# A change to a kernel

A Trainium2 kernel in raw Bass. Each change is traced through the code before it is run; then its result is given, and at the end why.

## The inputs

From the reference program:

~~~python
D_MODEL = 1024
BATCH = 1
SEQ = 512
DEPTH = 2
HEAD_DIM = 64
N_GROUP_HEADS = 4
GROUP_WIDTH = N_GROUP_HEADS * HEAD_DIM
MIX_WIDTH = 4 * GROUP_WIDTH
MLA_Q_RANK = 256
MLA_KV_RANK = 128
MLA_NOPE = 64
MLA_ROPE = 32
MLA_V = 64
SWA_KV_HEADS = 2
SWA_WINDOW = 128
IDX_HEADS = 8
IDX_DIM = 32
DSA_TOPK = 256
FOX_HEADS = 4
D_FF = 4 * D_MODEL
ROPE_THETA = 10000.0
Q_BLOCK = 128
EPS = 1e-6
IN_SPLITS = (
    MLA_Q_RANK, MLA_KV_RANK, MLA_ROPE,
    GROUP_WIDTH, SWA_KV_HEADS * HEAD_DIM, SWA_KV_HEADS * HEAD_DIM,
    GROUP_WIDTH, GROUP_WIDTH, GROUP_WIDTH, IDX_HEADS * IDX_DIM, IDX_DIM, IDX_HEADS,
    GROUP_WIDTH, GROUP_WIDTH, GROUP_WIDTH, FOX_HEADS,
)
IN_WIDTH = sum(IN_SPLITS)
DEPTH_2 = 1
DN_HEADS = 8
DN_DK = 128
DN_DV = 128
DN_QK_WIDTH = DN_HEADS * DN_DK
DN_WIDTH = DN_HEADS * DN_DV
CONV_K = 4
CHUNK = 64
DIL_CONFIGS = ((128, 1), (512, 4), (2048, 16))
HEADS_PER_GROUP = 4
ATTN_HEADS = HEADS_PER_GROUP * len(DIL_CONFIGS)
ATTN_HEAD_DIM = 64
def setup_inputs(seed=0):
    out = dict(first_inputs(seed))
    for name, value in second_inputs(seed + 1).items():
        if name != "x":
            out[name + "_2"] = value
    return out
def setup_inputs(seed=0):
    import zlib
    import numpy as np
    out = dict(_drawn_inputs(seed))
    spreads = {}
    factors = {'mla_q_norm': 8.0,
     'mla_kv_norm': 5.834,
     'swa_sinks': 8.0,
     'fox_b_f': 2.816,
     'norm_w_2': 6.739,
     'ada_b_2': 7.878,
     'a_log_2': 2.984,
     'dn_norm_w_2': 8.0,
     'final_norm_w_2': 2.79}
    for name, (base, spread) in spreads.items():
        noise = np.random.default_rng([zlib.crc32(name.encode()), seed]).standard_normal(out[name].shape)
        drawn = base * np.exp(spread * noise) if base else spread * noise
        out[name] = __import__('jax').numpy.asarray(drawn.astype(out[name].dtype))
    for name, factor in factors.items():
        out[name] = (out[name] * factor).astype(out[name].dtype)
    return out
~~~

## The kernel

This version passes the check below. Parts that the changes do not touch are left out, as marked.

~~~python
import itertools
from contextlib import ExitStack, contextmanager
import numpy as np
import concourse.bass as bass
from concourse import mybir
F32 = mybir.dt.float32
F32R = mybir.dt.float32r
BF16 = mybir.dt.bfloat16
ACT = mybir.ActivationFunctionType
ALU = mybir.AluOpType
AX_X = mybir.AxisListType.X
P = 128
S = 512
# ... lines 14 to 34 left out
QA, KA, BQ, BK, CQ, CK, QI, KI, DQ, DK = 0, 4, 8, 10, 12, 14, 16, 18, 19, 21
N_TURNED = 23
N_ROTATED = DQ
MLA_DIM = 96
# ... lines 39 to 45 left out
        self.eng, self.sem, self.n = eng, sem, 0
# ... lines 47 to 51 left out
    for _ in range(n):
        pe.matmul(bank[:, 0:P], ident_half[:], ident_half[:], start=True, stop=True)
class WeightRing:
    def __init__(self, nc, ctx):
# ... lines 56 to 59 left out
        self.split = ctx.enter_context(nc.semaphore("weights_split"))
# ... lines 61 to 118 left out
        sems = [ctx.enter_context(nc.semaphore(n)) for n in names.split()]
        yield sems
        clear(nc, sems)
class Part:
    def __init__(self, nc, ctx):
        self.nc, self.ctx, self.block, self.made = nc, ctx, None, []
    def sems(self, prefix, names):
# ... lines 126 to 150 left out
def opening(part, nc, sb, psum, weights, x, operand, small, a):
# ... lines 152 to 167 left out
    with ExitStack() as ctx:
# ... lines 169 to 174 left out
        sems, block = part.sems("opening", TAIL_SEMS + " filled cleared masked formed gains_landed vectors_landed others_landed "
# ... lines 176 to 296 left out
TAIL_SEMS = ("gain_landed tile_done summed gated squared totalled rooted renormed squared_again rooted_again scaled turned "
             "high_rows low_rows tail_own")
class Norm:
    def __init__(self, psum, x, weights, ident, eps, small, work, operand, sems, again=None, ident_half=None):
        self.ident_half = ident_half
        self.SLOTS, self.TURNS = work.shape[1] - 1, 2
        self.psum, self.x, self.weights, self.ident, self.eps = psum, x, weights, ident, eps
# ... lines 304 to 366 left out
    def bank(self, t, b):
        return self.psum[:, 2 * (t % self.TURNS) + b, :].rearrange("p (k c) -> p k c", k=4)
    def turn(self, pe, t):
        pe.wait_ge(self.scaled, t + 1)
        if t >= self.TURNS:
            pe.wait_ge(self.high_rows, 2 * (t - 1))
            pe.wait_ge(self.low_rows, 2 * (t - 1))
        for b in range(2):
            for k in range(4):
                mm = pe.transpose(self.bank(t, b)[:, k, :], self.rows[:, t % self.SLOTS, (4 * b + k) * P:(4 * b + k + 1) * P],
                                  self.ident[:])
            mm.then_inc(self.turned, 1)
# ... lines 379 to 403 left out
        psum, weights = self.psum, self.weights
# ... lines 405 to 411 left out
        psum, weights = self.psum, self.weights
# ... lines 413 to 511 left out
def attention(block, psum, jobs, stores, ident, ident_half, probs, probs_t, stats, sems, besides=None, ready={},
              freed=None, turns_ready=(), values_ready=(), held=None, fill=None):
    (scored, found, shifted, powered, inverted, normed, turned, copied_act, copied_dve, valued, stored, stored_low,
     dve_own, besides_done, sink_shifted, sink_powered) = sems
# ... lines 516 to 519 left out
    TB, OUT = 4, 6
# ... lines 521 to 524 left out
    def _(pe):
# ... lines 526 to 540 left out
        def turn(p):
            for j in (2 * p, 2 * p + 1):
                pe.wait_ge(normed, j + 1)
                if p:
                    if split_copies and j % 2:
                        pe.wait_ge(copied_dve, p)
                    elif split_copies:
                        pe.wait_ge(copied_act, p)
                    else:
                        pe.wait_ge(copied_act, j - 1)
                for b in range(jobs[j].width // P):
                    mm = pe.transpose(psum[:, TB + j % 2, b * P:(b + 1) * P],
                                      probs[:, j % PB, b * P:(b + 1) * P], ident[:])
                mm.then_inc(turned, 1)
# ... lines 555 to 594 left out
        own = Chain(dve, dve_own)
# ... lines 596 to 714 left out
ATTENTION_SEMS = ("scored found shifted powered inverted normed turned copied_act copied_dve valued stored stored_low "
                  "dve_own besides_done sink_shifted sink_powered")
def product_by_tokens(pe, psum, bank, weights, lhs, n_items, chunks, written=None, k=0):
# ... lines 718 to 729 left out
def product_by_channels(pe, psum, banks, weights, pair, chunks, written=None, ready=(), between=None):
# ... lines 731 to 736 left out
        for h, bank in enumerate(banks):
# ... lines 738 to 756 left out
class OutputProducts:
# ... lines 758 to 760 left out
        self.per_half, self.weights, self.lhs, self.psum, self.x = per_half, weights, lhs, psum, x
# ... lines 762 to 792 left out
    def bank(self, c, t):
        return self.psum[:, 2 + t % 2 if c else t, :].rearrange("p (k c) -> p k c", k=4)
    def turn(self, pe, c, t):
        n = T * c + t
        pe.wait_ge(self.scaled, n + 1)
        if c:
            pe.wait_ge(self.low_rows, T if t < 2 else T + t - 1)
        for k in range(4):
            mm = pe.transpose(self.bank(c, t)[:, k, :], self.scaled_rows[:, n % self.SLOTS, k * P:(k + 1) * P], self.ident[:])
        mm.then_inc(self.turned, 1)
# ... lines 803 to 837 left out
        out, high = (self.operand[:, 4 * c:4 * c + 4, j, t * P:(t + 1) * P] for j in (1, 0))
# ... lines 839 to 928 left out
def layers(nc, psum, x, operand, weights, consts, vectors, plans, small, besides_last, a, first, opened, begin):
    ident, ones, causal, (ident_half, causal_half, window), gate_forms, eps = consts
    all_gains, all_sinks, all_forget_bias = vectors
    table_rows = nc.inline_tensor(tables(), name="position_tables")
    for l, (_, n_out, n_down) in enumerate(plans):
        lay = ExitStack()
        def sb(name, shape, ctx=lay, dtype=F32):
            return ctx.enter_context(nc.sbuf_tensor(f"{name}_{l}", shape, dtype))
# ... lines 937 to 940 left out
        with opened if l == 0 else ExitStack() as whole:
            layer = first if l == 0 else whole.enter_context(part(nc))
            with ExitStack() as mix:
# ... lines 944 to 953 left out
                with ExitStack() as ctx:
                    n_selected, held, scores_ready, turns_ready, values_ready, picked = front(
# ... lines 956 to 963 left out
                with ExitStack() as ctx:
# ... lines 965 to 967 left out
                    sems = layer.sems(f"mix_{l}", ATTENTION_SEMS)
                    scored, powered, stored_low = sems[0], sems[3], sems[11]
# ... lines 970 to 1031 left out
    def __init__(self, psum, weights, turned_x, hidden, n, work, start, sems, summed=None):
        self.summed = summed
        self.psum, self.weights, self.turned_x, self.hidden, self.n, self.start = psum, weights, turned_x, hidden, n, start
        flat = work[:].rearrange("p r d -> p (r d)").rearrange("p (b s) -> p b s", s=S)
        self.relu, self.square = flat[:, 0:self.B], flat[:, self.B:2 * self.B]
        self.rectified, self.squared, self.rounded, self.low = sems
# ... lines 1038 to 1079 left out
def mlp(part, prefix, output, psum, x, weights, operand, hidden, n, work, per_half, ident, ident_half, eps, small, gain_row,
# ... lines 1081 to 1089 left out
    sems, block, input_ready = part.sems(prefix, names), part.block, (output.low_rows, 2 * T)
    rectified_1, squared_1, high_1, low_1, summed_1, masked = sems[n_tail:n_tail + 6]
    rectified, squares_done, high, low, biases_landed, rows_ready, columns_ready, bias_own = sems[-8:]
# ... lines 1093 to 1096 left out
        _, masks = besides[0]
# ... lines 1098 to 1193 left out
ROPED = (KI, QI, QI + 1)
SWAPPED = (BK, BQ, BQ + 1, CQ, CQ + 1, CK, CK + 1)
PAIR_TILES = ((KI, BK), (QI, QI + 1), (BQ, BQ + 1), (CQ, CQ + 1), (CK, CK + 1), (DQ, DQ + 1), (DK, DK + 1))
PAIR_COLS = (("ki", "ki", "ki", "ki", "bk"), ("qi",), ("bq",), ("cq_",), ("ck_",), ("dq",), ("dk",))
TOKEN_COLS = dict(A=("cv", "w"), B=("cq", "ckv", "kr", "f"), C=("bv", "dv"))
# ... lines 1199 to 1205 stand in the diff
    ang = np.arange(S, dtype=np.float32)[:, None] * freq[None, :]
    cos, sin = np.cos(ang).astype(np.float32).T, np.sin(ang).astype(np.float32).T
    found = np.zeros((P, TABLE_W), np.float32)
    for i, (size, step) in enumerate(((64, 1), (32, 2))):
        for r in range(P):
# ... lines 1211 to 1218 stand in the diff
        return tuple(rows(win, k, kk, COL[n], COL[n] + SPLITS[n]) for n in names)
    items, ends = [], []
    for kind, which in FRONT:
        if kind == "pair":
            items += [part(PAIR_COLS[which], k, KD // 2) for k in (0, KD // 2)]
        elif kind == "tokens":
# ... lines 1225 to 1231 left out
FRONT_ORDER = (
    "dense dense dense rope dense dense rope dense "
    "dense burst dense burst dense burst pick dense burst pick dense burst pick dense burst pick "
    "dense pick pick dense pick pick dense pick dense latent dense latent latent pick dense latent pick dense latent pick dense latent "
    "pick dense latent pick dense latent pick dense turn_q pick pick dense turn_q pick dense dense").split()
PICKS = 4
def front(part, prefix, psum, weights, operand, turned, values, lat, gates, chosen, gains, forget_bias, gate_forms, small, ident, ident_half, causal,
          table, table_rows, latent_t, gate_work, best, select, begin=None):
    base = weights.taken
    order = FRONT_ORDER
    count, step_of = select
    HEADS, DIM, B = 8, 32, 6
# ... lines 1244 to 1250 stand in the diff
    flat_lat = lat[:].rearrange("p t c -> p (t c)")
    w0 = tok("w")
    n_ring = len(SWAPPED)
    KR_TMP = 2
    def rectified_row(j, w):
        i = j % B
        return gate_work[:, i, 0:w] if i < 3 else flat_lat[:, (i - 3) * S:(i - 3) * S + w]
    def q_tmp(h):
        return flat_lat[64:96, (h % 3) * S:(h % 3 + 1) * S]
    def keys_rope(h):
        return turned[64:96, KA + h, :]
# ... lines 1262 to 1277 stand in the diff
    def steps():
        slot, d = 0, 0
        for kind, which in FRONT:
            n = {"pair": 2, "uq": 1, "ukv": 1}.get(kind) or (2 if which == "A" else 4)
            for i in range(n):
                yield kind, which, i, i == n - 1, slot, d
                d += 1
            slot += {"pair": 1, "uq": 2, "ukv": 2, "tokens": 0}[kind]
    @block.sync
    def _(sp):
        if begin is not None:
            weights.send(sp, base + 1)
            sp.wait_ge(*begin[0])
        sp.dma_start(table[:], table_rows[:]).then_inc(table_landed, 16)
        def dense():
            n_swaps = 0
            for kind, which, i, last, slot, d in steps():
                weights.send(sp, base + d + 1)
                if kind == "pair" and last:
                    for h, tile in enumerate(PAIR_TILES[which]):
                        if tile in SWAPPED:
                            r, n_swaps = n_swaps, n_swaps + 1
                            sp.wait_ge(raw_stored, 2 * slot + h + 1)
                            if r >= 4:
                                sp.wait_ge(roped_pool, r - 3)
# ... lines 1303 to 1322 stand in the diff
                if kind == "pair":
                    if i == 0:
                        free(slot)
                    for h in range(2):
                        for kk in range(KD // 2):
                            k = i * (KD // 2) + kk
                            mm = product(pe, psum[:, 2 * (slot % 2) + h, :], [w[j][:, kk, h * P:(h + 1) * P] for j in (0, 1)],
                                         [operand[:, k, j, :] for j in (0, 1)], start=(k == 0), stop=(k == KD - 1))
# ... lines 1331 to 1337 stand in the diff
                        for t in range(T):
                            if k == 0 and which == "B":
                                pe.wait_ge(rectified, 3 * HEADS - T + t + 1)
                            tile = slice(t * P, (t + 1) * P)
                            mm = product(pe, psum[:, 4 + t, 0:width], [operand[:, k, j, tile] for j in (0, 1)],
                                         [w[j][:, kk, :] for j in (0, 1)], start=(k == 0), stop=(k == KD - 1))
                elif kind == "uq":
                    for s in range(2):
                        free(slot + s)
# ... lines 1347 to 1352 left out
                else:
                    for s in range(2):
                        free(slot + s)
                        for hh in range(2):
                            h = 2 * s + hh
                            product(pe, psum[0:MLA_NOPE, 2 * ((slot + s) % 2) + hh, :],
                                    [w[j][:, 0, P * h:P * h + MLA_NOPE] for j in (0, 1)],
                                    [latent_t[:, 2, j, :] for j in (0, 1)], start=True, stop=True)
                    pe.wait_ge(gate_read, 1)
                    by_head = [w[j][:, 0, :].rearrange("p (h a c) -> p h a c", h=4, a=2)[:, :, 1, :] for j in (0, 1)]
                    for t in range(T):
                        tile = slice(t * P, (t + 1) * P)
                        mm = product(pe, psum[:, 4 + t // 2, 256 * (t % 2):256 * (t % 2 + 1)],
# ... lines 1366 to 1380 stand in the diff
                if b == 0:
                    pe.wait_ge(roped_dve, len(ROPED))
                    pe.wait_ge(tokens_stored, T)
                for r in range(4):
                    if b:
                        pe.wait_ge(rectified, 4 * (b - 1) + r + 1)
                    pe.matmul(psum[:, 4 + r, 0:(t + 1) * P],
                              turned[DIM * r:DIM * (r + 1), QI + b % 2, t * P:(t + 1) * P],
                              turned[DIM * r:DIM * (r + 1), KI, 0:(t + 1) * P], start=True, stop=True).then_inc(scored, 1)
                yield
        def latent():
# ... lines 1392 to 1394 left out
            pe.wait_ge(scaled, 2 * T)
            for k in range(3):
                for t in range(T):
                    mm = pe.transpose(psum[:, 4 + k, t * P:(t + 1) * P], lat[:, t, k * P:(k + 1) * P], ident[:])
                mm.then_inc(turned_rows, 1)
            for t in range(T):
                mm = pe.transpose(psum[0:MLA_DIM, 7, t * P:(t + 1) * P], lat[:, t, QW + 64:QW + KW + 32], ident[:])
            mm.then_inc(turned_rows, 1)
            yield
            pe.wait_ge(repeated, 1)
            pe.wait_ge(low, 1)
# ... lines 1406 to 1429 stand in the diff
            for kind, which, i, last, slot, d in steps():
                if d < n_dense - 1:
                    weights.high(act, base + d)
                if last:
                    act.wait_ge(weights.items_done, base + d + 1)
                if kind == "pair" and last:
                    for h, tile in enumerate(PAIR_TILES[which]):
                        act.activation(turned[:, tile, :], psum[:, 2 * (slot % 2) + h, :], ACT.Copy).then_inc(raw_stored, 1)
                elif kind == "tokens" and last:
                    if which == "B":
                        act.wait_ge(weighed, 3 * HEADS)
                    for t in range(T if which != "C" else T // 2):
                        out = {"A": values[:, t, 0:264], "B": lat[:, t, :], "C": values[:, t, 264:V_MLA]}[which]
                        act.activation(out, psum[:, 4 + t, 0:out.shape[1]], ACT.Copy).then_inc(tokens_stored, 1)
                elif kind == "uq":
                    act.wait_ge(roped_pool, n_ring)
                    for h in range(4):
# ... lines 1447 to 1453 stand in the diff
                    for b in range(2):
                        act.activation(values[:, 2 * b:2 * b + 2, V_MLA:V_MLA + 256],
                                       psum[:, 4 + b, :].rearrange("p (t c) -> p t c", t=2), ACT.Copy).then_inc(values_stored, 1)
                yield
        def burst():
            for b in range(6):
                t = 1 + b // 2
                for r in range(4):
                    j = 4 * b + r
                    act.wait_ge(scored, j + 1)
                    if j >= B:
                        act.wait_ge(weighed, j - B + 1)
                    act.activation(rectified_row(j, (t + 1) * P), psum[:, 4 + r, 0:(t + 1) * P],
                                   ACT.Relu).then_inc(rectified, 1)
                yield
        def latent():
            act.wait_ge(tokens_stored, 2 * T)
            act.wait_ge(weighed, 3 * HEADS)
            for t in range(T):
                o = t * (QW + KW)
                act.activation(junk[:, o:o + QW], lat[:, t, 0:QW], ACT.Square, accum_out=ss[:, t:t + 1]).then_inc(squared, 1)
                act.activation(junk[:, o + QW:o + QW + KW], lat[:, t, QW:QW + KW], ACT.Square,
                               accum_out=ss[:, 4 + t:5 + t]).then_inc(squared, 1)
            yield
            act.wait_ge(mean_ready, 2)
            act.activation(root, ms, ACT.Sqrt).then_inc(root_ready, 1)
            yield
            yield
            for k in range(3):
# ... lines 1483 to 1489 stand in the diff
            act.activation(gate_work[:, 1, :], gate_work[:, 1, :], ACT.Exp, scale=-1.0).then_inc(gate_exp, 1)
            yield
            act.wait_ge(gate_arg, 1)
            act.activation(gate_work[:, 1, :], gate_work[:, 1, :], ACT.Ln).then_inc(gate_log, 1)
            yield
            yield
        held["act"] = dense()
        woven(order[:-1], "dense", dense=held["act"], burst=burst(), latent=latent())
    @block.vector
    def _(dve):
        own = Chain(dve, dve_own)
        def dense():
            for kind, which, i, last, slot, d in steps():
                if d < n_dense - 1:
                    weights.low(dve, base + d)
                if kind == "tokens" and which == "C" and last:
                    dve.wait_ge(weights.items_done, base + d + 1)
                    for t in range(T // 2, T):
# ... lines 1508 to 1526 stand in the diff
                t = 1 + b // 2
                w = (t + 1) * P
                for r in range(4):
                    j = 4 * b + r
                    h = j % HEADS
                    dve.wait_ge(rectified, j + 1)
                    before = causal[:, S - w:S] if h == 0 else chosen[:, t - 1, 0:w]
                    dve.scalar_tensor_tensor(out=chosen[:, t - 1, 0:w], in0=rectified_row(j, w),
                                             scalar=values[:, t, w0 + h:w0 + h + 1], in1=before, op0=ALU.mult,
                                             op1=ALU.add).then_inc(weighed, 1)
                    dve.wait_ge(weighed, j + 1)
                yield
# ... lines 1539 to 1545 left out
        def latent():
# ... lines 1547 to 1564 left out
            dve.wait_ge(gates_turned, 1)
            dve.tensor_scalar(gate_work[:, 0, :], psum[:, 4, :], forget_bias, None, ALU.add).then_inc(gate_read, 1)
            dve.wait_ge(gate_read, 1)
            dve.scalar_tensor_tensor(out=gate_work[:, 1, :], in0=gate_work[:, 0, :], scalar=-1.0,
                                     in1=gate_work[:, 0, :], op0=ALU.mult, op1=ALU.max).then_inc(gate_abs, 1)
            own(dve.memset(gate_work[:, 2, :], 1.0))
# ... lines 1571 to 1578 stand in the diff
                                         in1=gate_work[:, 1, :], op0=ALU.min, op1=ALU.subtract))
            own(dve.tensor_tensor_scan(gate_work[:, 1, :], gate_work[:, 2, :], gate_work[:, 0, :], 0.0,
                                       ALU.mult, ALU.add))
            for i in range(2):
                own(dve.tensor_scalar(gates[:, i, :], gate_work[:, 1, :], gate_forms[:, 2 * i:2 * i + 1],
                                      gate_forms[:, 2 * i + 1:2 * i + 2], ALU.mult, ALU.add))
            yield
        def turn_q():
# ... lines 1587 to 1605 stand in the diff
            pool.wait_ge(swapped[r % 4], 64 * (r // 4 + 1))
            own(pool.tensor_tensor(other, other, sin_64, ALU.mult))
            own(pool.tensor_tensor(x, x, cos_64, ALU.mult))
            if tile == BK:
                own(pool.tensor_tensor(turned[64:128, BK + 1, :], x[64:128], other[64:128], ALU.add))
                pool.tensor_tensor(x[0:64], x[0:64], other[0:64], ALU.add).then_inc(roped_pool, 1)
            else:
                pool.tensor_tensor(x, x, other, ALU.add).then_inc(roped_pool, 1)
        pool.wait_ge(tokens_stored, 2 * T)
# ... lines 1615 to 1628 stand in the diff
    scores_ready = {0: ((raw_stored, 2 * len(PAIR_TILES) + 8), (q_sined, 4), (roped_pool, n_ring + 1 + 2), (copied_bk, 32)),
                    T: ((roped_pool, n_ring + 1 + 4),)}
    turns_ready = ((tokens_stored, 2 * T + T // 2),)
    values_ready = ((stored_dve, T - T // 2), (values_stored, 2))
    return n_selected, held, scores_ready, turns_ready, values_ready, (selected, n_selected)
# ... lines 1634 to 1717 left out
def convolved_heads(nc, psum, weights, turned_x, q_t, k_t, v_t, k_tok, v_tok, decay, beta_t, tok_cols, last_decay, conv_cols,
                    head_vecs, ident, ident_half, work, end, keep):
    before, sums_of_taps, squares, soft, sigmoids, scratch = work
# ... lines 1721 to 1726 left out
    NB, ROWS, TB = 4, 6, (4, 5, 7)
    LAG, REDUCE, NSQ = 4, 5, 4
# ... lines 1729 to 1735 left out
    with stage(nc, "x_stored zeroed copied convolved activated turned evicted squared reduced row_own rows_read rows_exp rows_log "
# ... lines 1737 to 1747 left out
        def _(pe):
# ... lines 1749 to 1753 left out
            def turn(c):
                if c >= len(TB):
                    b = c - len(TB)
                    if b // H == 0:
                        pe.wait_ge(evicted, b + 1)
                    elif b // H == 1:
                        pe.wait_ge(reduced, b + 1)
                    else:
                        pe.wait_ge(evicted, b - H + 1)
                if c // H == 1:
                    pe.wait_ge(squared, c + 1)
                    src = squares[c % NSQ]
                else:
                    pe.wait_ge(activated, c + 1)
                    src = tiles[c]
                for t in range(T):
                    mm = pe.transpose(psum[:, TB[c % len(TB)], t * P:(t + 1) * P], src[:, t * P:(t + 1) * P], ident[:])
                mm.then_inc(turned, 1)
# ... lines 1772 to 1847 left out
        def _(dve):
# ... lines 1849 to 1899 left out
            def reduce(c):
                q, h = c // H, c % H
                out = sums[:, q].rearrange("p (t h) -> p t h", t=T)[:, :, h]
                if q:
                    dve.wait_ge(turned, c + 1)
                    src = psum[:, TB[c % len(TB)], :]
                else:
                    dve.wait_ge(squared, c + 1)
                    src = squares[c % NSQ]
# ... lines 1909 to 1930 left out
        def _(pool):
            pool.wait_ge(x_stored, 16)
            for c in range(2 * H):
                if c < H:
                    pool.wait_ge(evicted, c + 1)
                    src = tokens(k_tok, c)
                else:
                    pool.wait_ge(activated, c + 1)
                    src = by_token(tiles[c])
# ... lines 1940 to 1944 left out
def woven(order, held=None, **programs):
    for name in order:
        if name in programs:
            next(programs[name], None)
    for name, program in programs.items():
        if name != held:
            finish_woven(program)
def finish_woven(program):
    for _ in program:
# ... lines 1954 to 1958 left out
def delta_order():
    order = []
# ... lines 1961 to 1969 left out
def delta(nc, psum, weights, turned_x, spilled, staging, q_t, k_t, k_tok, v_tok, decay_rows, beta_t, tok_cols, last_decay,
# ... lines 1971 to 1981 left out
    order = delta_order()
# ... lines 1983 to 1988 left out
    def slot(i):
# ... lines 1990 to 1997 left out
    with stage(nc, "beta_out beta_in formed argued decayed exp_ready lower_ready attn_ready q_decayed blocks_out "
# ... lines 1999 to 2056 left out
            def dense():
                for p in range(pairs):
                    for m in range(KD):
                        if m % (KD // 2) == 0:
                            weights.send(sp, start + 2 * p + 2 * m // KD + 1)
                        if m == 3 and p:
                            spill(2 * p - 1)
                        if m == KD - 1:
                            spill(2 * p)
                        yield
                spill(2 * pairs - 1)
# ... lines 2068 to 2071 left out
        def _(pe):
            def form():
                for i in range(N):
                    t, g = i // G, i % G
                    tile = slice(t * P, (t + 1) * P)
                    bank = 3 * (i % 2)
# ... lines 2078 to 2174 left out
            def dense():
                for p in range(pairs):
                    for i in range(2):
                        w = weights.take(pe)
                        for h in range(2):
                            if i == 0 and p:
                                pe.wait_ge(evicted, 2 * (p - 1) + h + 1)
                            for kk in range(KD // 2):
                                k = i * (KD // 2) + kk
                                mm = product(pe, psum[:, DENSE + h, :], [w[j][:, kk, h * P:(h + 1) * P] for j in (0, 1)],
                                             [turned_x[:, k, j, :] for j in (0, 1)], start=(k == 0), stop=(k == KD - 1))
                                if kk == KD // 2 - 1:
                                    if h:
                                        weights.used(mm)
                                    elif i:
                                        mm.then_inc(chunk_done, 1)
                                if kk % 2:
                                    yield
            woven(order, form=form(), level=level(), scan=scan(), dense=dense())
        @block.scalar
        def _(act):
            def form():
                for i in range(N):
                    t, g = i // G, i % G
                    bank, dec = 3 * (i % 2), decs[i % 2]
# ... lines 2200 to 2210 left out
            def turn():
                act.wait_ge(inverted, 1)
                act.activation(matrix(inverse_t), matrix(inverse).rearrange("p r c -> p c r"), ACT.Copy).then_inc(inverse_turned, 1)
                yield
# ... lines 2215 to 2245 left out
            def dense():
                for p in range(pairs):
                    for m in range(KD):
                        if m % (KD // 2) == 0:
                            weights.high(act, start + 2 * p + 2 * m // KD)
                        if m == 1 and p:
                            act.wait_ge(weights.items_done, start + 2 * p)
                            evict(2 * p - 1)
                        if m == 3 * KD // 4:
                            act.wait_ge(chunk_done, p + 1)
                            evict(2 * p)
                        yield
                act.wait_ge(weights.items_done, start + 2 * pairs)
                evict(2 * pairs - 1)
            woven(order, form=form(), turn=turn(), level=level(), scan=scan(), dense=dense())
        @block.vector
        def _(dve):
# ... lines 2263 to 2265 left out
            def form():
                for i in range(N):
                    t, g = i // G, i % G
                    bank, dec = 3 * (i % 2), decs[i % 2]
# ... lines 2270 to 2340 left out
            def dense():
                for p in range(pairs):
                    for m in range(KD):
                        if m % (KD // 2) == 0:
                            weights.low(dve, start + 2 * p + 2 * m // KD)
                        yield
# ... lines 2347 to 2407 left out
def permuted(view, group):
# ... lines 2409 to 2427 left out
def second_part(nc, psum, x, turned_x, weights, consts, vectors, masks, plan, small, out, a):
# ... lines 2429 to 2431 left out
    _, n_conv, n_out, KB = plan
    n_conv += weights.taken
    with ExitStack() as all2:
        def sb(name, shape, ctx=all2, dtype=F32):
            return ctx.enter_context(nc.sbuf_tensor(name, shape, dtype))
# ... lines 2437 to 2455 left out
                                    (sb("before", [P, 3, S + 3], c2), sb("tap_sums", [P, 2, S], c2), [b[:, i, :] for b in (sb("squares", [P, 2, S], c2),
                                      x[:, 3, :].rearrange("p (i s) -> p i s", i=2)) for i in range(2)],
                                     sb("soft", [H, 2, S], c2), sb("sigmoids", [2 * H, S], c2)[:],
                                     (x[0:H, 0, :].rearrange("p (a s) -> p a s", a=2), x[0:H, 2, 0:4 * T], x[0:H, 1, 0:S],
                                      x[0:H, 1, S:2 * S])), n_conv, (x, x_kept))
# ... lines 2461 to 2497 left out
PROJECT_ORDER = ("dense dense gated dense gated dense gated dense gated dense gated dense gated dense gated dense gated dense gated "
                 "dense gated dense dense dense dense dense gated dense dense dense").split()
def projected_and_gated(part, psum, weights, operand, o_tok, z, y_pair, gate_a, junk, spilled, cols, ident, o_stats, v_t, q, k, v, C):
# ... lines 2501 to 2503 left out
    order = PROJECT_ORDER
    found = [(dst[:, c, :], c // 2) for dst in (v_t, q, k) for c in range(C)]
# ... lines 2506 to 2514 left out
        def dense():
            for d in range(2 * pairs):
                weights.send(sp, base + d + 1)
                if d == 12:
                    sp.wait_ge(turned, H)
                    sp.dma_start(gate_a, spilled[H:2 * H].rearrange("c p s -> p c s")).then_inc(gate_landed, 16)
                yield
        woven(order, dense=dense())
    @block.tensor
    def _(pe):
        def dense():
            for p in range(pairs):
                if p >= 2:
                    pe.wait_ge(stored, 2 * (p - 1))
                for i in range(2):
                    w = weights.take(pe)
                    for h in range(2):
                        for kk in range(KD // 2):
                            kc = i * (KD // 2) + kk
                            mm = product(pe, psum[:, 2 * (p % 2) + h, :], [w[j][:, kk, h * P:(h + 1) * P] for j in (0, 1)],
                                         [operand[:, kc, j, :] for j in (0, 1)], start=(kc == 0), stop=(kc == KD - 1))
                    weights.used(mm)
                    yield
# ... lines 2538 to 2563 left out
        woven(order, dense=dense(), gated=gated_steps())
    @block.scalar
    def _(act):
        def dense():
            for p in range(pairs):
                for i in range(2):
                    weights.high(act, base + 2 * p + i)
                    if i:
                        act.wait_ge(weights.items_done, base + 2 * p + 2)
                        if 2 * p == 2 * C:
                            act.wait_ge(o_squared, N_STATS)
                        for h in range(2):
                            dst, g = found[2 * p + h]
                            act.activation(in_order(dst, g), permuted(psum[:, 2 * (p % 2) + h, :], g),
                                           ACT.Copy).then_inc(stored, 1)
                    yield
# ... lines 2580 to 2612 left out
        woven(order, dense=dense(), gated=gated_steps())
    @block.vector
    def _(dve):
        own = Chain(dve, o_own)
        def dense():
            for d in range(2 * pairs):
                weights.low(dve, base + d)
                yield
# ... lines 2621 to 2644 left out
        woven(order, dense=dense(), gated=gated_steps())
    return stored, v_stored, low, gate_ready
def dilated_attention(part, ready, freed, psum, q, k, v, y, stats, C, window_incl, causal, residues, ident, ident_half, sb):
# ... lines 2648 to 2661 left out
    sems = part.sems("dilated", ATTENTION_SEMS)
# ... lines 2663 to 2665 left out
    scored, powered = sems[0], sems[3]
    return (scored, len(jobs)), (powered, len(jobs))
GATE_ORDER = "dense merge dense merge dense merge dense merge dense merge dense merge dense merge dense".split()
def gate_and_merge_weights(part, scores_done, powers_done, psum, weights, operand, gate_b, z, spilled_z, y, y_pair, stats, lse, top, pair, ident, C):
    base = weights.taken
    order = GATE_ORDER
    (z_landed, stored, logged, z_ready, weighted, turned, dve_own, summed_lse, powered, spread_done, weighed, high,
     low) = part.sems("merge", "z_landed stored logged z_ready weighted turned dve_own summed_lse powered spread_done "
# ... lines 2674 to 2682 left out
    def _(pe):
        def dense():
            for p in range(KD // 2):
                if p == 0:
                    pe.wait_ge(*powers_done)
                if p >= 2:
                    pe.wait_ge(stored, 2 * (p - 1))
                for i in range(2):
                    w = weights.take(pe)
                    for h in range(2):
                        for kk in range(KD // 2):
                            kc = i * (KD // 2) + kk
                            mm = product(pe, psum[:, 2 * (p % 2) + h, :], [w[j][:, kk, h * P:(h + 1) * P] for j in (0, 1)],
                                         [operand[:, kc, j, :] for j in (0, 1)], start=(kc == 0), stop=(kc == KD - 1))
                    weights.used(mm)
                    yield
        def merge():
            yield
            pe.wait_ge(dve_own, 1)
            for g in range(GROUPS):
                for b in range(T):
                    src = stats[:, 3, 16 * g + b:16 * g + b + 13:4]
# ... lines 2705 to 2725 left out
        woven(order, dense=dense(), merge=merge())
    @block.scalar
    def _(act):
        def dense():
            for p in range(KD // 2):
                for i in range(2):
                    weights.high(act, base + 2 * p + i)
                    if i:
                        act.wait_ge(weights.items_done, base + 2 * p + 2)
                        for h in range(2):
                            act.activation(gate_b[:, 2 * p + h, :], psum[:, 2 * (p % 2) + h, :],
                                           ACT.Sigmoid).then_inc(stored, 1)
                    yield
# ... lines 2739 to 2755 left out
        woven(order, dense=dense(), merge=merge())
    @block.vector
    def _(dve):
        own = Chain(dve, dve_own)
        def dense():
            for d in range(KD):
                weights.low(dve, base + d)
                yield
# ... lines 2764 to 2803 left out
        woven(order, dense=dense(), merge=merge())
# ... lines 2805 to 2814 left out
    sems = part.sems("last", TAIL_SEMS + " x_landed gate_taken merged_done high low out_landed")
    block = part.block
    x_landed, gate_taken, merged_done, high, low, out_landed = sems[-6:]
# ... lines 2818 to 2870 left out
def program(nc, a, out):
    with ExitStack() as ctx:
        def sb(name, shape, dtype=F32, ctx=ctx):
            return ctx.enter_context(nc.sbuf_tensor(name, shape, dtype))
        psum = ctx.enter_context(nc.psum_tensor("psum", [P, 8, 512], F32))
# ... lines 2876 to 2889 left out
        consts, vectors, vectors_2, begin = opening(first, nc, sb, psum, weights, x, operand, small, a)
# ... lines 2891 to 2918 left out
~~~

## The check

Each version is built for the chip and then run in the instruction-level simulator with its race detector on. The run must end, and the outputs must be finite and agree with the reference within bounds. A version can fail by a data race, a semaphore race, a deadlock, NaN or inf, wrong values, a read of memory that it has not written, or a refusal by the build. The simulator fills memory that was never written with NaN and refuses most reads of bytes that still belong to an earlier tile. The race detector takes semaphore waits and drains, with what follows from them, as order. Queue order serves between TensorE's matmuls and transposes, except in the row-tile case below; on another engine it does not order a compute instruction's write after an earlier compute instruction's read, whatever the distance. It also counts as data races, when nothing orders them, two engines on one PSUM bank and 32-partition quadrant, reads included; two matmuls from different row tiles of one tiling mode into one bank and quadrant; and two Pool instructions in which different Q7 cores both read or both write the same 16 partitions, the cores being counted from each operand's start partition. A wait on an engine's compute instruction covers its earlier compute instructions. Most reads of SBUF or PSUM bytes last written under another tensor's name are refused, padding included.

## Change 1, to the kernel above

~~~diff
--- before.py
+++ after.py
@@ -1199,7 +1199,7 @@
 LATENT_W = 420
 FRONT = ([("pair", 0), ("pair", 1)] + [("tokens", "A")] + [("pair", 2), ("pair", 3), ("pair", 4)] + [("tokens", "B")]
          + [("pair", 5), ("pair", 6), ("ukv", None), ("uq", None), ("tokens", "C")])
-TABLE_W = 4 * S + P
+TABLE_W = 4 * S
 def tables():
     half = 32
     freq = (1.0 / (ROPE_THETA ** (np.arange(half, dtype=np.float32) * np.float32(2.0) / 64))).astype(np.float32)
@@ -1211,8 +1211,6 @@
             f = step * (r % (size // 2))
             found[r, 2 * i * S:(2 * i + 1) * S] = cos[f]
             found[r, (2 * i + 1) * S:(2 * i + 2) * S] = sin[f] if r % size >= size // 2 else -sin[f]
-    for r in range(P):
-        found[r, 4 * S + (r ^ 16)] = 1.0
     return found
 def front_items(win, wuq, wukv):
     def part(names, k, kk):
@@ -1244,7 +1242,6 @@
     QW, KW = SPLITS["cq"], SPLITS["ckv"]
     ss, ms, root, rstd = (small[:, 8 * i:8 * i + 8] for i in range(4))
     cos_64, sin_64, cos_32, sin_32 = (table[:, i * S:(i + 1) * S] for i in range(4))
-    swap_32 = table[:, 4 * S:4 * S + P]
     ring = turned[:, QA:QA + 4, :]
     spread_f = gate_work[:, 2, :].rearrange("p (t c) -> p t c", t=T)
     junk = gate_work.rearrange("p i s -> p (i s)")
@@ -1262,16 +1259,20 @@
     def query_rope(h):
         return turned[64:96, QA + h, :]
     n_selected = min(count, PICKS * order.count("pick"))
-    names = ("table_landed raw_stored tokens_stored values_stored stored_dve swapped_0 swapped_1 swapped_2 swapped_3 roped_pool "
-             "roped_dve permuted scored rectified weighed selected squared mean_ready root_ready dve_own scaled turned_rows "
-             "kr_stored high low repeated gates_turned gate_read gate_abs gate_exp gate_arg gate_log kr_permuted kr_sined "
-             "q_permuted q_sined pool_own copied_bk")
+    names = ("table_landed raw_stored tokens_stored values_stored stored_dve swapped_0 swapped_1 swapped_2 swapped_3 "
+             "ki_swapped qi_swapped_0 qi_swapped_1 kr_swapped q_swapped_0 q_swapped_1 q_swapped_2 q_swapped_3 roped_pool "
+             "roped_dve scored rectified weighed selected squared mean_ready root_ready dve_own scaled turned_rows "
+             "kr_stored high low repeated gates_turned gate_read gate_abs gate_exp gate_arg gate_log kr_sined "
+             "q_sined pool_own copied_bk")
     sems, block, held = part.sems(prefix, names), part.block, {}
     (table_landed, raw_stored, tokens_stored, values_stored, stored_dve, swapped_0, swapped_1, swapped_2, swapped_3,
-     roped_pool, roped_dve, permuted, scored, rectified, weighed, selected, squared, mean_ready, root_ready, dve_own, scaled,
+     ki_swapped, qi_swapped_0, qi_swapped_1, kr_swapped, q_swapped_0, q_swapped_1, q_swapped_2, q_swapped_3,
+     roped_pool, roped_dve, scored, rectified, weighed, selected, squared, mean_ready, root_ready, dve_own, scaled,
      turned_rows, kr_stored, high, low, repeated, gates_turned, gate_read, gate_abs, gate_exp, gate_arg, gate_log,
-     kr_permuted, kr_sined, q_permuted, q_sined, pool_own, copied_bk) = sems
+     kr_sined, q_sined, pool_own, copied_bk) = sems
     swapped = (swapped_0, swapped_1, swapped_2, swapped_3)
+    index_swapped = (ki_swapped, qi_swapped_0, qi_swapped_1)
+    q_swapped = (q_swapped_0, q_swapped_1, q_swapped_2, q_swapped_3)
     n_dense = order.count("dense")
     held["high"] = lambda act: weights.high(act, base + n_dense - 1)
     held["low"] = lambda dve: weights.low(dve, base + n_dense - 1)
@@ -1303,20 +1304,46 @@
                             for b in range(4):
                                 sp.dma_start(ring[32 * b:32 * b + 32, r % 4, :],
                                              turned[32 * (b ^ 1):32 * (b ^ 1) + 32, tile, :]).then_inc(swapped[r % 4], 16)
+                        elif tile in ROPED:
+                            i = ROPED.index(tile)
+                            sp.wait_ge(raw_stored, 2 * slot + h + 1)
+                            for b in range(8):
+                                sp.dma_start(gate_work[16 * b:16 * b + 16, i, :],
+                                             turned[16 * (b ^ 1):16 * (b ^ 1) + 16, tile, :]).then_inc(index_swapped[i], 16)
                     if which == 3:
                         sp.wait_ge(roped_pool, 1)
                         sp.dma_start(turned[64:128, BK, :], turned[0:64, BK, :]).then_inc(copied_bk, 16)
                         sp.dma_start(turned[0:64, BK + 1, :], turned[64:128, BK + 1, :]).then_inc(copied_bk, 16)
                 yield
             sp.wait_ge(copied_bk, 32)
-        woven(order, dense=dense())
+        def swap_halves(dst, src, sem):
+            for b in range(2):
+                sp.dma_start(dst[16 * b:16 * b + 16], src[16 * (1 - b):16 * (1 - b) + 16]).then_inc(sem, 16)
+        def latent():
+            for _ in range(3):
+                yield
+            sp.wait_ge(kr_stored, 1)
+            sp.wait_ge(repeated, 1)
+            swap_halves(q_tmp(KR_TMP), keys_rope(0), kr_swapped)
+            for _ in range(4):
+                yield
+            for h in range(3):
+                sp.wait_ge(raw_stored, 2 * 9 + h + 1)
+                if h == KR_TMP:
+                    sp.wait_ge(roped_pool, n_ring + 1)
+                swap_halves(q_tmp(h), query_rope(h), q_swapped[h])
+            yield
+        def turn_q():
+            sp.wait_ge(raw_stored, 2 * 9 + 4)
+            sp.wait_ge(roped_pool, n_ring + 2)
+            swap_halves(q_tmp(3), query_rope(3), q_swapped[3])
+            yield
+        woven(order, dense=dense(), latent=latent(), turn_q=turn_q())
     @block.tensor
     def _(pe):
         def free(slot):
             if slot >= 2:
                 pe.wait_ge(raw_stored, 2 * (slot - 1))
-            if slot in (2, 3):
-                pe.wait_ge(roped_dve, 1 if slot == 2 else 3)
         def dense():
             for kind, which, i, last, slot, d in steps():
                 w = weights.take(pe)
@@ -1331,7 +1358,7 @@
                 elif kind == "tokens":
                     if i == 0 and which == "C":
                         pe.wait_ge(values_stored, 2)
-                        pe.wait_ge(kr_sined, 1)
+                        pe.wait_ge(kr_stored, 1)
                     per, width = w[0].shape[1], w[0].shape[2]
                     for kk in range(per):
                         k = i * per + kk
@@ -1366,15 +1393,6 @@
                                      [latent_t[:, 2, j, tile] for j in (0, 1)], by_head, start=True, stop=True)
                 weights.used(mm)
                 yield
-        def rope():
-            pe.wait_ge(table_landed, 16)
-            pe.wait_ge(raw_stored, 1)
-            pe.matmul(psum[:, 0, :], swap_32, turned[:, KI, :], start=True, stop=True).then_inc(permuted, 1)
-            yield
-            for h in range(2):
-                pe.wait_ge(raw_stored, 3 + h)
-                pe.matmul(psum[:, 2 + h, :], swap_32, turned[:, QI + h, :], start=True, stop=True).then_inc(permuted, 1)
-            yield
         def burst():
             for b in range(6):
                 t = 1 + b // 2
@@ -1406,24 +1424,12 @@
             for t in range(T):
                 mm = pe.transpose(psum[:, 4, t * P:(t + 1) * P], spread_f[:, t, :], ident[:])
             mm.then_inc(gates_turned, 1)
-            pe.wait_ge(kr_stored, 1)
-            pe.wait_ge(pool_own, 1)
-            pe.matmul(psum[0:MLA_DIM, 7, :], swap_32[0:MLA_DIM, 0:MLA_DIM], turned[0:MLA_DIM, KA, :], start=True,
-                      stop=True).then_inc(kr_permuted, 1)
             yield
             pe.wait_ge(low, 3)
             yield
             yield
-        def turn_q():
-            for s in range(2):
-                for hh in range(2):
-                    h = 2 * s + hh
-                    pe.wait_ge(raw_stored, 2 * 9 + h + 1)
-                    pe.matmul(psum[0:MLA_DIM, 2 * ((9 + s) % 2) + hh, :], swap_32[0:MLA_DIM, 0:MLA_DIM],
-                              turned[0:MLA_DIM, QA + h, :], start=True, stop=True).then_inc(q_permuted, 1)
-                yield
         held["pe"] = dense()
-        woven(order[:-1], "dense", dense=held["pe"], rope=rope(), burst=burst(), latent=latent(), turn_q=turn_q())
+        woven(order[:-1], "dense", dense=held["pe"], burst=burst(), latent=latent())
     @block.scalar
     def _(act):
         def dense():
@@ -1447,7 +1453,6 @@
                         act.activation(turned[0:MLA_DIM, QA + h, :],
                                        psum[0:MLA_DIM, 2 * ((slot + h // 2) % 2) + h % 2, :], ACT.Copy).then_inc(raw_stored, 1)
                 elif kind == "ukv":
-                    act.wait_ge(kr_permuted, 1)
                     for h in range(4):
                         act.activation(turned[0:MLA_NOPE, KA + h, :],
                                        psum[0:MLA_NOPE, 2 * ((slot + h // 2) % 2) + h % 2, :], ACT.Copy).then_inc(raw_stored, 1)
@@ -1483,7 +1488,6 @@
                 act.wait_ge(turned_rows, k + 1)
                 act.activation(latent_t[:, k, 0, :], psum[:, 4 + k, :], ACT.Copy, scale=gains[:, k:k + 1]).then_inc(high, 1)
             act.wait_ge(turned_rows, 4)
-            act.wait_ge(pool_own, 1)
             act.activation(keys_rope(0), psum[64:96, 7, :], ACT.Copy).then_inc(kr_stored, 1)
             yield
             act.wait_ge(gate_abs, 1)
@@ -1508,19 +1512,19 @@
                         dve.tensor_copy(values[:, t, 264:V_MLA], psum[:, 4 + t, 0:V_MLA - 264]).then_inc(stored_dve, 1)
                 yield
         def rope():
-            def turn(i, tile, bank):
+            def turn(i, tile):
                 x, tmp = turned[:, tile, :], gate_work[:, i, :]
-                dve.wait_ge(permuted, i + 1)
-                own(dve.tensor_tensor(tmp, psum[:, bank, :], sin_32, ALU.mult))
+                dve.wait_ge(index_swapped[i], 16 * 8)
+                own(dve.tensor_tensor(tmp, tmp, sin_32, ALU.mult))
                 own(dve.tensor_tensor(x, x, cos_32, ALU.mult))
                 dve.tensor_tensor(x, x, tmp, ALU.add).then_inc(roped_dve, 1)
             dve.wait_ge(table_landed, 16)
             if begin is not None:
                 begin[1](dve)
-            turn(0, KI, 0)
-            yield
-            turn(1, QI, 2)
-            turn(2, QI + 1, 3)
+            turn(0, KI)
+            yield
+            turn(1, QI)
+            turn(2, QI + 1)
             yield
         def burst():
             for b in range(6):
@@ -1571,8 +1575,8 @@
             yield
             dve.wait_ge(gate_exp, 1)
             dve.tensor_scalar(gate_work[:, 1, :], gate_work[:, 1, :], 1.0, None, ALU.add).then_inc(gate_arg, 1)
-            dve.wait_ge(kr_permuted, 1)
-            dve.tensor_tensor(q_tmp(KR_TMP), psum[64:96, 7, :], sin_32[64:96], ALU.mult).then_inc(kr_sined, 1)
+            dve.wait_ge(kr_swapped, 16 * 2)
+            dve.tensor_tensor(q_tmp(KR_TMP), q_tmp(KR_TMP), sin_32[64:96], ALU.mult).then_inc(kr_sined, 1)
             yield
             dve.wait_ge(gate_log, 1)
             own(dve.scalar_tensor_tensor(out=gate_work[:, 0, :], in0=gate_work[:, 0, :], scalar=0.0,
@@ -1587,19 +1591,14 @@
             for s in range(2):
                 for hh in range(2):
                     h = 2 * s + hh
-                    dve.wait_ge(q_permuted, h + 1)
-                    dve.wait_ge(roped_pool, n_ring + 1 + (1 if h == 3 else 0))
-                    dve.tensor_tensor(q_tmp(h), psum[64:96, 2 * ((9 + s) % 2) + hh, :], sin_32[64:96],
-                                      ALU.mult).then_inc(q_sined, 1)
+                    dve.wait_ge(q_swapped[h], 16 * 2)
+                    dve.tensor_tensor(q_tmp(h), q_tmp(h), sin_32[64:96], ALU.mult).then_inc(q_sined, 1)
                 yield
         held["dve"] = dense()
         woven(order[:-1], "dense", dense=held["dve"], rope=rope(), burst=burst(), pick=pick(), latent=latent(), turn_q=turn_q())
     @block.gpsimd
     def _(pool):
         own = Chain(pool, pool_own)
-        if begin is not None:
-            pool.wait_ge(*begin[0])
-        own(pool.memset(turned[0:64, KA, :], 0.0))
         pool.wait_ge(table_landed, 16)
         for r, tile in enumerate(SWAPPED):
             x, other = turned[:, tile, :], ring[:, r % 4, :]
@@ -1615,14 +1614,14 @@
         pool.wait_ge(squared, 2 * T)
         pool.tensor_copy(spread_f.rearrange("p t (h c) -> p t h c", h=4),
                          spread(lat[:, :, LATENT_W - 4:LATENT_W], 3, 32)).then_inc(repeated, 1)
-        pool.wait_ge(kr_permuted, 1)
+        pool.wait_ge(kr_swapped, 16 * 2)
         pool.wait_ge(kr_sined, 1)
         own(pool.tensor_tensor(keys_rope(0), keys_rope(0), cos_32[64:96], ALU.mult))
         for h in (1, 2, 3):
             own(pool.tensor_tensor(keys_rope(h), keys_rope(0), q_tmp(KR_TMP), ALU.add))
         pool.tensor_tensor(keys_rope(0), keys_rope(0), q_tmp(KR_TMP), ALU.add).then_inc(roped_pool, 1)
         for h in range(4):
-            pool.wait_ge(q_permuted, h + 1)
+            pool.wait_ge(q_swapped[h], 16 * 2)
             own(pool.tensor_tensor(query_rope(h), query_rope(h), cos_32[64:96], ALU.mult))
             pool.wait_ge(q_sined, h + 1)
             pool.tensor_tensor(query_rope(h), query_rope(h), q_tmp(h), ALU.add).then_inc(roped_pool, 1)
~~~

### Trace

1. Hunks in order.
- `TABLE_W` loses P columns, and `tables()` loses the r^16 permutation.
- `swap_32` goes.
- Semaphores: `permuted`, `kr_permuted` and `q_permuted` leave. `ki_swapped`, two `qi_swapped`, `kr_swapped` and four `q_swapped` arrive.
- SP `dense` gains 8 DMAs per ROPED tile into `gate_work[:, i, :]`. SP gains `latent` and `turn_q`, which write `q_tmp` (lat, partitions 64:96).
- PE loses the `roped_dve` wait in `free`, `rope`, the bank 7 permutation and `turn_q`. Tokens C waits `kr_stored`.
- ACT loses the `kr_permuted` and `pool_own` waits.
- DVE multiplies the swapped SBUF copies by sine in place.
- Pool loses the `begin[0]` wait and the KA memset, and waits on the swap semaphores.

2. Table. Four S-wide tables remain, and `found[r, 2*i*S:...]` ends at 4S for i=1. The readers `cos_64` to `sin_32` end there too. No printed line still names `swap_32`.

3. Permutation values. For b=0..7 the DMA puts rows 16*(b^1) at 16*b, which is r^16. `swap_halves` does the same inside 64:96. The sine sign (`r % size >= size // 2` positive) is unchanged, so the arithmetic is the same.

4. Counts. FRONT gives d: pair0 0-1, pair1 2-3, A 4-5, pairs 2-4 6-11, B 12-15, pairs 5-6 16-19, ukv 20, uq 21, C 22-25. Slots are 0..6 for the pairs, 7-8 for ukv and 9-10 for uq. `raw_stored` reaches 14, 18, then 22. KI waits 1, QI waits 3, QI+1 waits 4, which match `2 * slot + h + 1`. `query_rope(h)` waits 19+h, which is the uq copy h. All match.

5. Do the ROPED copies race with the in-place rotation? DVE waits `index_swapped[i]` at 16*8 = 128, exactly eight DMAs on a semaphore of its own. The Trainium skill's DMA page says only the full increment proves landing, and this is the full one. Both `tmp` and `x` are touched by DVE only afterwards, so the source read is covered. KI is rewritten after its DMA read it. All 128 partitions of `tmp` are written.

6. Does anything else use `gate_work` rows 0-2 then? ACT's `rectified_row` writes come after `scored`, and PE's first burst waits `roped_dve, len(ROPED)` = 3. The junk and spread writes are later still. Before it, `raw_stored` 1 follows ACT's and PE's earlier work. SP itself waits `begin[0]` first in layer 0. What `begin[1](dve)` does is left out; whether it touches bytes under `gate_work` cannot be told.

7. PE `free`. The removed waits protected banks 0, 2 and 3 against DVE reading permuted results there. DVE now reads no PSUM in `rope`. For slot 2 the wait `raw_stored` 2 covers ACT's reads of banks 0-1; for slot 3, value 4 covers banks 2-3.

8. Weave for SP. Counting FRONT_ORDER: latent 1 follows dense 16; 2 and 3 follow dense 17; 4 follows 18; 5 follows 19; 6 follows 20; 7 follows 21; 8 follows 22; `turn_q` follows 23 and 24. SP's `latent` yields three times, does the key swap at latent 4, rests through 5-7, and swaps queries 0-2 at latent 8. That is after d=21, the uq item.

9. Can SP's waits starve the weights? At latent 4 SP has executed the send with argument base+18. ACT's `kr_stored` is in its fourth latent step, after d=17. `repeated` comes from Pool after `squared` 8, whose ring tiles were swapped by d=11. At latent 8, after the send with base+22, `raw_stored` 21 needs uq, index 21: argument 22 counts it. `roped_pool` 8 needs `kr_sined`, in a DVE latent step, so after d=21 at most. The `gate_exp` before it comes from ACT's fifth step. No later item's products are needed. The body of `send` is left out.

10. `turn_q` on SP, after base+23: it waits `raw_stored` 22 and `roped_pool` 7+2 = 9. Value 9 is Pool's query 0, needing `q_swapped[0]` (sent at latent 8) and `q_sined` 1. DVE does that after its d=22. DVE reaches h=3 only in its second step and waits `q_swapped[3]` = 32. Pool's h=3 waits the same semaphore. No cycle. The second `turn_q` call finds the generator exhausted, and `next(..., None)` absorbs that.

11. Overwrite of lat. `q_tmp(2)` is flat columns 1024:1536, which includes token 2's forget columns at 1256:1260. Pool's read is covered by `repeated`; PE's transposes by `kr_stored` through `turned_rows` 4; ACT's squares precede `kr_stored`; DVE's scaling precedes `scaled` 8. `q_tmp(0)` and `q_tmp(1)` are later on the same waiting queue. Query 2 reuses `q_tmp(2)`: `roped_pool, n_ring + 1` = 8 is raised by the last key add. Query 3 reuses `q_tmp(0)`: 9 is raised after query 0's add.

12. Key and query sources. `keys_rope(0)` is stored before `kr_stored`. Pool rewrites it after `kr_swapped` 32, two DMAs. Query sources follow `raw_stored`, and Pool rewrites after `q_swapped[h]` 32. The QA tiles also served as ring slots; ACT's uq copy waits `roped_pool, n_ring` = 7 first.

13. Removed waits elsewhere. ACT's `kr_permuted` before ukv protected PE's read of turned[0:64, KA]; that read is gone, and the swap reads partitions 64:96 only. The memset only supplied that matmul. Is Pool now too early in layer 0? It waits `table_landed`, and SP sends the table after `begin[0]`, so the order carries over. Its first ring operation also waits `swapped`.

14. Tokens C writes banks 4-7. Bank 7's only late reader is now ACT's `kr_stored` copy, and tokens C waits on exactly that. Banks 4-5 are covered by `values_stored` 2, bank 6 by `high` (before `kr_stored`) and PE's `low, 3`. The gate read of bank 4 is covered by ukv's `gate_read`. So dropping `kr_sined` loses nothing.

15. Legality. DVE's `q_tmp(h)` and `sin_32[64:96]` both start at partition 64, and the rope operands both at 0. The DMAs are plain F32 SBUF copies with partitions in dim 0. Semaphores: +8 −3 = 5 more per front against the 256 on the core, of which some are reserved; the live total cannot be formed from the printed parts. The name string and the unpacking list the same names in the same order.

16. Weighing. No certain fault appears. The riskiest new access is the reuse of `q_tmp(2)` and `q_tmp(0)` by SP, closed by `sp.wait_ge(roped_pool, n_ring + 1)` and `n_ring + 2`. What remains open is the unseen `begin[1]` beside the earlier `gate_work` DMA write, and the semaphore total. The forecast is a pass.

Verdict before the run: it passes the check (chance of passing: 80 in 100).

### Result

The version passed the check. It also gave the right result on a Trainium2 chip.

## Why change 1 passed

A near version deadlocked:

~~~text
DeadlockException: Deadlock detected!
simulate(): machine quiescent with 31 timeline(s) still parked — deadlock:
  core 0 I-1824: parked on SemWait { wait: SyncWait { sync_type: semaphore, id: 150, ant_name: Some("front_0_q_swapped_0"), wait_mode: sem_ge_imm, wait_value: Some(32), wait_reg: None }, receive_overhead_ns: 7 }
  core 0 I-1921: parked on SemWait { wait: SyncWait { sync_type: semaphore, id: 150, ant_name: Some("front_0_q_swapped_0"), wait_mode: sem_ge_imm, wait_value: Some(32), wait_reg: None }, receive_overhead_ns: 35 }
[cut]
~~~

From that version to this one:

~~~diff
--- before.py
+++ after.py
@@ -1321,5 +1321,5 @@
                 sp.dma_start(dst[16 * b:16 * b + 16], src[16 * (1 - b):16 * (1 - b) + 16]).then_inc(sem, 16)
         def latent():
-            for _ in range(4):
+            for _ in range(3):
                 yield
             sp.wait_ge(kr_stored, 1)
~~~

The place most easily broken is the number of SP `latent` steps against the calls in `FRONT_ORDER`. That order calls `latent` 8 times. With `for _ in range(3)`, calls 1 to 3 yield, call 4 sends the key swap, calls 5 to 7 yield, and call 8, after the 22nd dense step, sends query swaps 0 to 2. SP's `turn_q` comes after the 23rd dense step. It waits `sp.wait_ge(roped_pool, n_ring + 2)`, which is 9. Pool raises that only after query 0, which needs `pool.wait_ge(q_swapped[h], 16 * 2)`.

With `range(4)` the key swap falls in call 5 and the query swaps would need a ninth call. They are left to `finish_woven`, behind `turn_q` on the same SP stream. SP then waits for Pool's 9, while Pool waits for DMAs that SP has not issued.

The message shows two instructions, I-1824 and I-1921, parked on `front_0_q_swapped_0` for 32. They are likely the Pool and DVE waits; the message names no engine, and SP's own wait is not among the printed lines.

The rule comes from the code of `woven`: steps beyond the named calls run only after the whole order.

The trace in hindsight. The forecast was right. Steps 8 to 10 decided it: the eighth call, after the 22nd dense step, sends the query swaps, and `turn_q` follows with its wait for 9. Recounts of 26 items, `raw_stored` 22, `n_ring` 7 and five more semaphores agree. Step 16 ranked the reuse of `q_tmp` as the riskiest access; the near version shows that the call count was at least as tight, with no spare call. Steps 6, 9, 15 and 16 left `begin[1]`, the body of `send` and the semaphore total open. The pass settles for this kernel that the simulator's check finds no fault there, and the separate chip run gave the right result.

To carry over. When DMA sends are added as steps of a woven generator, count its yields against its calls in the order, and check that each send comes before any wait on the same engine that depends on it.
